# A change to a kernel

A Trainium2 kernel in Tile. Each change is traced through the code before it is run; then its result is given, and at the end why.

## The inputs

From the reference program:

~~~python
D_MODEL = 1024
BATCH = 1
SEQ = 256
DEPTH = 1
DEC_BATCH = 1
DEC_SEQ = 1024
PAST_LEN = 128
SG_HEADS = 4
SG_WIDTH = D_MODEL // 2
SG_HEAD_DIM = SG_WIDTH // SG_HEADS
SG_CHUNK = 128
GLA_HEADS = 4
GLA_K_WIDTH = D_MODEL // 4
GLA_V_WIDTH = D_MODEL // 2
GLA_DK = GLA_K_WIDTH // GLA_HEADS
GLA_DV = GLA_V_WIDTH // GLA_HEADS
GLA_CHUNK = 64
GLA_GATE_RANK = 16
GLA_GATE_NORMALIZER = 16.0
SPLIT_SIZES = (SG_WIDTH, SG_WIDTH, GLA_K_WIDTH, GLA_K_WIDTH, GLA_V_WIDTH, GLA_V_WIDTH, GLA_GATE_RANK, GLA_GATE_RANK)
SPLIT_IDX = tuple(int(i) for i in np.cumsum(SPLIT_SIZES)[:-1])
IN_COLS = int(sum(SPLIT_SIZES))
D_MIX = SG_WIDTH + GLA_V_WIDTH
D_FF = ((8 * D_MODEL // 3 + 127) // 128) * 128
CONV_WIDTH = 3
N_MOD = 6
EPS = 1e-6
kernel_name = "hymba_style_sg_gla_bidir_encoder"
_first_inputs = setup_inputs
_narrow_inputs = setup_inputs
~~~

The reference program's inputs, by name, type and shape:

~~~text
x_prompt: float32 [1, 256, 1024]
x_sample: float32 [1, 1024, 1024]
c_prompt: float32 [1, 1024]
c_sample: float32 [1, 1024]
w_ada: float32 [1, 1024, 6144]
b_ada: float32 [1, 6144]
g_pre_mix: float32 [1, 1024]
g_post_mix: float32 [1, 1024]
g_pre_ffn: float32 [1, 1024]
g_post_ffn: float32 [1, 1024]
w_in: float32 [1, 1024, 2592]
w_s: float32 [1, 4, 128, 128]
b_s: float32 [1, 4, 128]
g_vn: float32 [1, 512]
g_out_a: float32 [1, 512]
w_gf: float32 [1, 16, 256]
b_gf: float32 [1, 256]
w_gb: float32 [1, 16, 256]
b_gb: float32 [1, 256]
g_out_b: float32 [1, 512]
w_out: float32 [1, 1024, 1024]
w_up: float32 [1, 1024, 5632]
w_conv: float32 [1, 3, 5632]
b_conv: float32 [1, 5632]
w_down: float32 [1, 2816, 1024]
~~~

## The kernel

This version passes the check below.

~~~python
from contextlib import ExitStack
import concourse.bass as bass
import concourse.tile as tile
from concourse import mybir
from concourse.masks import make_identity
from concourse._compat import with_exitstack
F32 = mybir.dt.float32
F32R = mybir.dt.float32r
BF16 = mybir.dt.bfloat16
U8 = mybir.dt.uint8
AF = mybir.ActivationFunctionType
ALU = mybir.AluOpType
PSUM = bass.MemoryType.PSUM
DRAM = bass.MemoryType.DRAM
P = 128
D = 1024
KT = 8
NTOK = 1280
NT = 10
NH = 4
CH = 64
DFF = 2816
NFF = DFF // P
EPS = 1e-6
QKL_BLOCKS = ((0, 256), (256, 512), (768, 512))
@with_exitstack
def encoder_kernel(ctx: ExitStack, tc: tile.TileContext, x_prompt, x_sample, c_prompt, c_sample,
                   w_ada, b_ada, g_pre_mix, g_post_mix, g_pre_ffn, g_post_ffn, w_in, w_s, b_s,
                   g_vn, g_out_a, w_gf, b_gf, w_gb, b_gb, g_out_b, w_out, w_up, w_conv, b_conv,
                   w_down, out_p, out_s):
    nc = tc.nc
    w_ada, w_in, w_out, w_up, w_down = w_ada[0], w_in[0], w_out[0], w_up[0], w_down[0]
    def pool(name, bufs=1, side="left", space=None):
        if space is None:
            cm = tc.tile_pool(name=name, bufs=bufs, side=side, reuse_waits="tile")
        else:
            cm = tc.tile_pool(name=name, bufs=bufs, space=space)
        p = cm.__enter__()
        return p, lambda: cm.__exit__(None, None, None)
    def x_rows(t):
        return x_prompt[0, P * t:P * t + P, :] if t < 2 else x_sample[0, P * (t - 2):P * (t - 1), :]
    def out_rows(t):
        return out_p[0, P * t:P * t + P, :] if t < 2 else out_s[0, P * (t - 2):P * (t - 1), :]
    dram, dram_close = pool("scratch", space=DRAM)
    qk_d = [dram.tile([P, 2, NTOK], F32, name=f"qk_d{i}") for i in range(2)]
    vr_d = [dram.tile([NTOK, 512], F32, name=f"vr_d{i}") for i in range(2)]
    m_d = dram.tile([NTOK, D], F32, name="m_d")
    x1_d = dram.tile([NTOK, D], F32, name="x1_d")
    h2_d = dram.tile([P, KT, 640], F32, name="h2_d")
    cp, cp_close = pool("const")
    wp, wp_close = pool("wp", side="right")
    h1p, h1_close = pool("h1")
    wx, wx_close = pool("wx", side="right")
    gpa, gpa_close = pool("gpa", bufs=2, space=PSUM)
    gpb, gpb_close = pool("gpb", bufs=2, space=PSUM)
    mm, mm_close = pool("mm", bufs=4, space=PSUM)
    wstate = {"i": 0, "wx": wx, "nx": 5}
    gstate = [gpa, gpb]
    def gtile(name, shape=(P, 512)):
        gstate.reverse()
        return gstate[1].tile(list(shape), F32, tag="g", name=name)
    def wslot(name):
        i = wstate["i"]
        wstate["i"] += 1
        if i % (5 + wstate["nx"]) < 5:
            return wp.tile([P, 2, 512], F32R, tag="w", name=name, bufs=5)
        return wstate["wx"].tile([P, 2, 512], F32R, tag="w", name=name, bufs=wstate["nx"])
    def raw_tile(name):
        return wp.tile([P, 512], F32, tag="raw", name=name, bufs=3)
    def split(w, raw, eng=None):
        nc.scalar.activation(w[:, 0, :], raw, AF.Copy)
        (eng or nc.gpsimd).tensor_tensor(out=w[:, 1, :], in0=raw, in1=w[:, 0, :].bitcast(F32), op=ALU.subtract)
    def rstd_of(pl, ssq, n, scale, eps, tag):
        ms = pl.tile([P, n], F32, tag="rm_" + tag, name="ms", bufs=2)
        nc.gpsimd.tensor_scalar(ms, ssq, scale, eps, op0=ALU.mult, op1=ALU.add)
        r = pl.tile([P, n], F32, tag="rr_" + tag, name="rstd", bufs=2)
        nc.gpsimd.tensor_tensor(out=r, in0=ms, in1=mhalf.to_broadcast([P, n]) if n > 1 else mhalf, op=ALU.pow)
        return r
    nc.scalar.preload_act_table_set("natural_log_exp_and_others")
    ident = cp.tile([P, P], F32, name="ident")
    make_identity(nc, ident)
    mhalf = cp.tile([P, 1], F32, name="mhalf")
    nc.vector.memset(mhalf, -0.5)
    zcol = cp.tile([P, 16], F32, name="zcol")
    nc.vector.memset(zcol, 0.0)
    su, su_close = pool("startup", side="right")
    crt = raw_tile("craw")
    craw, craw2 = crt[0:16, 0:P], crt[0:16, P:2 * P]
    nc.sync.dma_start(craw[0:8, :], c_prompt[0].rearrange("(k p) -> k p", p=P))
    nc.sync.dma_start(craw[8:16, :], c_sample[0].rearrange("(k p) -> k p", p=P))
    rows1 = raw_tile("rows1")[0:100, 0:P]
    o = 0
    R1 = {}
    def put(name, ap, n):
        nonlocal o
        nc.scalar.dma_start(rows1[o:o + n, :], ap)
        R1[name] = o
        o += n
    r128 = lambda ap: ap.rearrange("(k p) -> k p", p=P)
    put("g_pre_mix", r128(g_pre_mix[0]), 8)
    put("b_ada", r128(b_ada[0]), 48)
    put("g_pre_ffn", r128(g_pre_ffn[0]), 8)
    put("g_post_mix", r128(g_post_mix[0]), 8)
    put("g_post_ffn", r128(g_post_ffn[0]), 8)
    put("b_s", b_s[0], 4)
    put("g_out_a", r128(g_out_a[0]), 4)
    put("g_out_b", r128(g_out_b[0]), 4)
    R1["bg"] = o
    nc.scalar.dma_start(rows1[o:o + 4, 0:64], b_gf[0].rearrange("(h d) -> h d", d=64))
    nc.scalar.dma_start(rows1[o:o + 4, 64:128], b_gb[0].rearrange("(h d) -> h d", d=64))
    o += 4
    n1 = o
    c1 = cp.tile([P, n1], F32, name="c1")
    cs = cp.tile([P, KT, 32], F32, name="cs")
    nc.vector.memset(cs, 0.0)
    csil = craw2
    nc.scalar.activation(csil, craw, AF.Exp, scale=-1.0)
    nc.vector.tensor_scalar(csil, csil, 1.0, None, op0=ALU.add)
    nc.vector.reciprocal(csil, csil)
    nc.vector.tensor_tensor(out=csil, in0=csil, in1=craw, op=ALU.mult)
    pt = gtile("pt_c")
    nc.tensor.transpose(pt[:, 0:16], csil, ident[0:16, 0:16])
    for s in range(2):
        nc.vector.tensor_copy(cs[:, :, s], pt[:, 8 * s:8 * s + 8])
    pt = gtile("pt_r1")
    nc.tensor.transpose(pt[:, 0:n1], rows1[0:n1, :], ident[0:n1, 0:n1])
    nc.vector.tensor_copy(c1, pt[:, 0:n1])
    def col(name, n):
        return c1[:, R1[name]:R1[name] + n]
    def bc2(ap, n):
        return ap.unsqueeze(2).to_broadcast([P, n, 2])
    def mod_finish(G, ps):
        mrow = raw_tile(f"mrow{G}")
        nc.scalar.activation(mrow, ps, AF.Copy)
        pt = gtile(f"pt_mod{G}", (P, 4, P))
        for j in range(4):
            nc.tensor.transpose(pt[:, j, :], mrow[:, P * j:P * j + P], ident)
        m = cp.tile([P, 16, 2], F32, name=f"modT{G}")
        nc.vector.tensor_tensor(
            out=m.rearrange("p (g j) s -> p g j s", g=4),
            in0=pt.rearrange("p j (g r) -> p g j r", g=4)[:, :, :, 0:2],
            in1=c1[:, R1["b_ada"] + 16 * G:R1["b_ada"] + 16 * G + 16].rearrange("p (g j) -> p g j", g=4)
            .unsqueeze(3).to_broadcast([P, 4, 4, 2]), op=ALU.add)
        return m
    xts = {}
    def load_x(t):
        xts[t] = su.tile([P, D], F32, tag="x", name=f"x{t}", bufs=3)
        nc.sync.dma_start(xts[t], x_rows(t))
    def prep_x(t):
        xt = xts[t]
        sq = raw_tile(f"sq{t}").bitcast(BF16)
        ssq = su.tile([P, 1], F32, tag="ssq", name=f"ssq{t}", bufs=3)
        nc.scalar.activation(sq, xt, AF.Square, accum_out=ssq)
        r = rstd_of(su, ssq, 1, 1.0 / D, EPS, "x")
        nc.vector.tensor_scalar(xt, xt, r, None, op0=ALU.mult)
    def transpose_x(t):
        xt = xts[t]
        for hf in range(2):
            pt = gtile(f"pt_x{t}_{hf}", (P, 4, P))
            for j in range(4):
                kt = 4 * hf + j
                nc.tensor.transpose(pt[:, j, :], xt[:, P * kt:P * kt + P], ident)
            c0 = P * t if t < 2 else P * ((t - 2) % 4)
            dst = xrs[t][:, 4 * hf:4 * hf + 4, c0:c0 + P]
            if hf:
                nc.scalar.activation(dst, pt, AF.Copy)
            else:
                nc.vector.tensor_copy(dst, pt)
    hh = h1p.tile([P, KT, NTOK], F32R, name="h1hi")
    hl = h1p.tile([P, KT, NTOK], F32R, name="h1lo")
    AB = cp.tile([P, KT, 2, 2], F32, name="AB")
    def prep_h1(t0, n, kt):
        s = 0 if t0 == 0 else 1
        xs = xrs[t0 // P][:, kt, 0:n]
        nc.vector.tensor_scalar(xs, xs, AB[:, kt, 1, s:s + 1], AB[:, kt, 0, s:s + 1], op0=ALU.mult, op1=ALU.add)
        hs = hh[:, kt, t0:t0 + n]
        nc.scalar.activation(hs, xs, AF.Copy)
        nc.vector.tensor_tensor(out=hl[:, kt, t0:t0 + n], in0=xs, in1=hs.bitcast(F32), op=ALU.subtract)
    def new_xr(t0):
        x = su.tile([P, KT, 512], F32, tag="xr", name=f"xr{t0}", bufs=1)
        xrs.update({t: x for t in range(t0, t0 + 4)})
    xrs = {t: x for x in [su.tile([P, KT, 256], F32, name="xr0")] for t in (0, 1)}
    new_xr(2)
    was, wqk = {}, {}
    for t in range(2, 5):
        load_x(t)
    rawl = raw_tile("rawl")[:, 0:256].rearrange("p (k c) -> p k c", k=KT)
    nc.sync.dma_start(rawl, w_in[:, 2560:2592].rearrange("(k p) c -> p k c", p=P))
    def load_kt(kt):
        was[kt] = su.tile([P, KT, 2, P], F32, tag="wa", name=f"wa{kt}", bufs=3)
        for c in range(2):
            nc.sync.dma_start(was[kt][:, :, c, :],
                              w_ada[:, D * c + P * kt:D * c + P * kt + P].rearrange("(k p) c -> p k c", p=P))
        raw = raw_tile(f"raw_qk{kt}")
        nc.sync.dma_start(raw, w_in[P * kt:P * kt + P, 1024:1536])
        wqk[kt] = wslot(f"wqk{kt}")
        split(wqk[kt], raw)
    mrows = {}
    def mod_mm(kt):
        ps = gpa.tile([P, 512], F32, tag="g", name=f"ps_mod0_{kt}")
        for k in range(KT):
            g = k % 4
            nc.tensor.matmul(ps[32 * g:32 * g + 32, 0:256], cs[:, k, :], was[kt][:, k].rearrange("p a c -> p (a c)"),
                             start=(k < 4), stop=(k >= 4))
        mrow = mrows[kt] = raw_tile(f"mrow0_{kt}")[:, 0:256]
        nc.scalar.activation(mrow, ps[:, 0:256], AF.Copy)
    def mod_tr(kt):
        mrow = mrows[kt]
        pt = gpa.tile([P, 512], F32, tag="g", name=f"pt_mod0_{kt}")
        for c in range(2):
            nc.tensor.transpose(pt[:, P * c:P * c + P], mrow[:, P * c:P * c + P], ident)
        ab = AB[:, kt]
        nc.vector.tensor_reduce(out=ab, in_=pt[:, 0:256].rearrange("p (c g r) -> p c r g", c=2, g=4)[:, :, 0:2, :],
                                op=ALU.add, axis=mybir.AxisListType.X)
        bcol = c1[:, R1["b_ada"] + kt:R1["b_ada"] + kt + 9:8]
        nc.vector.tensor_tensor(out=ab, in0=ab, in1=bcol.unsqueeze(2).to_broadcast([P, 2, 2]), op=ALU.add)
        gcol = c1[:, R1["g_pre_mix"] + kt:R1["g_pre_mix"] + kt + 1]
        nc.vector.tensor_scalar(ab[:, 1, :], ab[:, 1, :], 1.0, gcol, op0=ALU.add, op1=ALU.mult)
    wl = []
    for kh in range(2):
        w = wslot(f"wl{kh}")
        src = rawl[:, 4 * kh:4 * kh + 4, :].unsqueeze(2).to_broadcast([P, 4, 4, 32])
        v = lambda i: w[:, i, :].rearrange("p (k r c) -> p k r c", k=4, r=4)
        nc.scalar.activation(v(0), src, AF.Copy)
        nc.vector.tensor_tensor(out=v(1), in0=src, in1=v(0).bitcast(F32), op=ALU.subtract)
        wl.append(w)
    load_kt(0)
    for t in range(2, 5):
        prep_x(t)
    load_x(5)
    load_kt(1)
    prep_x(5)
    transpose_x(2)
    mod_mm(0)
    transpose_x(3)
    mod_tr(0)
    for t in range(4, 6):
        transpose_x(t)
    sg, sg_close = pool("sg")
    L = sg.tile([P, NTOK], F32R, name="L")
    def mm3(ps, pairs, mids):
        n = len(pairs)
        for i, (st, mv) in enumerate(pairs):
            for f in mids.get(i, ()):
                f()
            nc.tensor.matmul(ps, st, mv, start=(i == 0), stop=(i == n - 1))
    def qk_step(acc, kt):
        for t0, n, ct, ps in acc:
            if ct == 0:
                st = [wl[kt // 4][:, i, P * (kt % 4):P * (kt % 4) + P] for i in range(2)]
            else:
                st = [wqk[kt][:, i, P * (ct - 1):P * ct] for i in range(2)]
            for i, (w, h) in enumerate(((0, hh), (0, hl), (1, hh))):
                nc.tensor.matmul(ps, st[w], h[:, kt, t0:t0 + n], start=(kt == 0 and i == 0),
                                 stop=(kt == KT - 1 and i == 2), skip_group_check=True)
    def qk_done(acc):
        for t0, n, ct, ps in acc:
            if ct == 0:
                nc.scalar.activation(L[0:96, t0:t0 + n], ps[0:96], AF.Copy)
                nc.vector.tensor_tensor(out=L[32:64, t0:t0 + n], in0=ps[32:64],
                                        in1=L[32:64, t0:t0 + n].bitcast(F32), op=ALU.subtract)
            else:
                isq = ct < 3
                ev = sg.tile([P, 512], F32, tag="ev", name=f"ev{t0}_{ct}", bufs=2)
                nc.scalar.activation(ev[:, 0:n], ps, AF.Copy, scale=0.125 if isq else 1.0)
                nc.sync.dma_start(qk_d[(ct - 1) % 2][:, 0 if isq else 1, t0:t0 + n], ev[:, 0:n])
    def mtile(name):
        return mm.tile([P, 512], F32, tag="mm", name=name)
    acc = [(256, 512, ct, mtile(f"ps_qkS0_{ct}") if ct < 4 else gpb.tile([P, 512], F32, tag="g", name="ps_qkS0_4"))
           for ct in range(5)]
    for kt in range(KT):
        if kt + 2 < KT:
            load_kt(kt + 2)
        prep_h1(256, 512, kt)
        if kt + 1 < KT:
            mod_mm(kt + 1)
        qk_step(acc[:3], kt)
        if kt + 1 < KT:
            mod_tr(kt + 1)
        qk_step(acc[3:], kt)
        if kt in (1, 2):
            load_x(kt - 1)
        if kt in (3, 4):
            prep_x(kt - 3)
        if kt in (4, 5):
            transpose_x(kt - 4)
        if kt > 4:
            load_x(kt + 1)
    for kt in range(KT):
        prep_h1(0, 256, kt)
    qk_done(acc)
    new_xr(6)
    for t in range(6, 9):
        prep_x(t)
    load_x(9)
    prep_x(9)
    acc = [(0, 256, ct, (mtile(f"ps_qkP_{ct}") if ct < 4 else gpb.tile([P, 512], F32, tag="g", name="ps_qkP_4"))[:, 0:256])
           for ct in range(5)]
    for kt in range(KT):
        qk_step(acc, kt)
        if kt % 2 == 1:
            transpose_x(6 + kt // 2)
    for kt in range(KT):
        prep_h1(768, 512, kt)
    qk_done(acc)
    su_close()
    mo, mo_close = pool("mod", side="right")
    wgr = raw_tile("wgr")[0:96, :].rearrange("p (h c) -> p h c", h=NH)
    wg = sg.tile([96, NH, P], F32R, name="wg")
    nc.vector.memset(wgr, 0.0)
    for r in range(3):
        nc.scalar.dma_start(wgr[32 * r:32 * r + 16, :, 0:64], w_gf[0].rearrange("r (h d) -> r h d", d=64))
        nc.scalar.dma_start(wgr[32 * r + 16:32 * r + 32, :, 64:128], w_gb[0].rearrange("r (h d) -> r h d", d=64))
    nc.vector.tensor_copy(wg, wgr)
    nc.vector.tensor_tensor(out=wg[64:96], in0=wgr[64:96], in1=wg[64:96].bitcast(F32), op=ALU.subtract)
    gvn = sg.tile([P, 512], F32, name="gvn")
    nc.scalar.dma_start(gvn, g_vn.to_broadcast([P, 512]))
    wsr = raw_tile("wsr").rearrange("p (h c) -> p h c", h=NH)
    nc.scalar.dma_start(wsr, w_s[0].rearrange("h i j -> i h j"))
    wsT = sg.tile([P, NH, P], F32, name="wsT")
    mods, mwa = {}, {}
    msteps = [(G, k) for G in (1, 2) for k in range(KT)]
    def mod_load(i):
        G, k = msteps[i]
        mwa[i] = mo.tile([P, 2048], F32, tag="wa", name=f"wa{G}_{k}", bufs=3)
        nc.sync.dma_start(mwa[i], w_ada[P * k:P * k + P, 2048 * G:2048 * G + 2048])
    def mod_step(i):
        G, k = msteps[i]
        if k == 0:
            mods[G] = mtile(f"ps_mod{G}")
        w = mwa.pop(i)
        for g in range(4):
            nc.tensor.matmul(mods[G][32 * g:32 * g + 32, :], cs[:, k, :], w[:, 512 * g:512 * g + 512],
                             start=(k == 0), stop=(k == KT - 1))
        if i + 3 < len(msteps):
            mod_load(i + 3)
        if k == KT - 1:
            mods[G] = mod_finish(G, mods[G])
    for i in range(3):
        mod_load(i)
    mi = 0
    acc = [(768, 512, ct, mtile(f"ps_qkS1_{ct}") if ct < 3 else gpb.tile([P, 512], F32, tag="g", name=f"ps_qkS1_{ct}"))
           for ct in range(5)]
    for kt in range(KT):
        qk_step(acc, kt)
        if kt in (2, 4, 6):
            mod_step(mi)
            mi += 1
    qk_done(acc)
    pt = gtile("pt_ws", (P, NH, P))
    for h in range(NH):
        nc.tensor.transpose(pt[:, h, :], wsr[:, h, :], ident)
    nc.vector.tensor_copy(wsT, pt)
    def load_one(name, kt, ca, cb):
        raw = raw_tile(f"raw_{name}{kt}")
        nc.sync.dma_start(raw[:, 0:256], w_in[P * kt:P * kt + P, ca:ca + 256])
        nc.sync.dma_start(raw[:, 256:512], w_in[P * kt:P * kt + P, cb:cb + 256])
        w = wslot(f"w_{name}{kt}")
        split(w, raw, nc.vector if name == "a0" or kt % 2 else None)
        return w
    def group_mm(t, ws, name, mids):
        ps = mm.tile([P, 512], F32, tag="mm", name=f"ps_{name}{t}")
        ops = []
        for kt in range(KT):
            a, b = hh[:, kt, P * t:P * t + P], hl[:, kt, P * t:P * t + P]
            ops += [(a, ws[kt][:, 0, :]), (a, ws[kt][:, 1, :]), (b, ws[kt][:, 0, :])]
        mm3(ps, ops, mids)
        return ps
    def group_a(p, t, ws, mids):
        ps = group_mm(t, ws, f"ga{p}_", mids)
        vr = sg.tile([P, 512], F32, tag="ev", name=f"vr{p}_{t}", bufs=2)
        e = sg.tile([P, 256], F32, tag="er", name=f"er{p}_{t}", bufs=2)
        nc.scalar.activation(e, ps[:, 256:512], AF.Exp, scale=-1.0)
        nc.scalar.activation(vr[:, 0:256], ps[:, 0:256], AF.Copy)
        nc.scalar.activation(e, e, AF.Ln, bias=1.0)
        nc.scalar.activation(e, e, AF.Exp, scale=-1.0)
        nc.vector.tensor_tensor(out=vr[:, 256:512], in0=ps[:, 256:512], in1=e, op=ALU.mult)
        nc.sync.dma_start(vr_d[p][P * t:P * t + P, :], vr)
    sgs = {}
    def group_b(p, t, ws, mids):
        ps = group_mm(t, ws, f"gb{p}_", mids)
        pv = ps.rearrange("p (a h c) -> p a h c", a=2, h=2)
        st = sg.tile([P, 2, 6], F32, tag="bst", name="bst", bufs=2)
        mv = sg.tile([P, 2, 2], F32, tag="mv", name="mv", bufs=2)
        for i in range(2):
            nc.vector.bn_stats(st[:, i, :], pv[:, 1, i, :])
        for i in range(2):
            nc.vector.bn_aggr(mv[:, i, :], st[:, i, :])
        ua = sg.tile([P, 2, 2, P], F32, tag="ev", name="ua", bufs=2)
        u = ua[:, 0]
        nc.scalar.activation(u, pv[:, 0], AF.Copy)
        r = rstd_of(sg, mv[:, :, 1], 2, 1.0, EPS, "v")
        vn = sg.tile([P, 2, P], F32, tag="er", name="vn", bufs=2)
        for i in range(2):
            nc.vector.tensor_scalar(vn[:, i, :], pv[:, 1, i, :], mv[:, i, 0:1], r[:, i:i + 1],
                                    op0=ALU.subtract, op1=ALU.mult)
        sgs[(p, t)] = (ua, vn)
    def sg_mix(p, t):
        ua, vn = sgs.pop((p, t))
        u, a = ua[:, 0], ua[:, 1]
        mx = gtile(f"mx{p}_{t}")
        for i in range(2):
            nc.tensor.matmul(mx[:, P * i:P * i + P], wsT[:, 2 * p + i, :], vn[:, i, :], start=True, stop=True)
        nc.vector.tensor_tensor(out=a, in0=mx[:, 0:256].rearrange("p (h c) -> p h c", h=2),
                                in1=gvn[:, 256 * p:256 * p + 256].rearrange("p (h c) -> p h c", h=2), op=ALU.mult)
        ssq = sg.tile([P, 2], F32, tag="assq", name="assq", bufs=2)
        for i in range(2):
            bs = R1["b_s"] + 2 * p + i
            nc.vector.scalar_tensor_tensor(out=a[:, i, :], in0=a[:, i, :], scalar=c1[:, bs:bs + 1], in1=u[:, i, :],
                                           op0=ALU.add, op1=ALU.mult)
            nc.scalar.activation(vn[:, i, :], a[:, i, :], AF.Square, accum_out=ssq[:, i:i + 1])
        r = rstd_of(sg, ssq, 2, 1.0 / P, EPS, "a")
        for i in range(2):
            nc.gpsimd.tensor_scalar(a[:, i, :], a[:, i, :], r[:, i:i + 1], 0.0, op0=ALU.mult, op1=ALU.add)
        nc.sync.dma_start(m_d[P * t:P * t + P, 256 * p:256 * p + 256], a.rearrange("p h c -> p (h c)"))
    ga = wo = pm = None
    RING = 6
    def gla_setup():
        nonlocal smask, mask, T, scT, St, bdqs, klp
        smask = ga.tile([P, 256], F32, name="smask")
        nc.vector.memset(smask, 1.0)
        sm3 = smask.rearrange("p (c t) -> p c t", t=CH)
        nc.vector.memset(sm3[0:64, :, 0:1], 0.0)
        nc.vector.memset(sm3[64:128, :, CH - 1:CH], 0.0)
        mf = ga.tile([P, P], F32, name="mf")
        nc.gpsimd.memset(mf, 1.0)
        for half in range(2):
            rows = mf[64 * half:64 * half + 64]
            nc.gpsimd.affine_select(out=rows[:, 0:64], in_=rows[:, 0:64], compare_op=ALU.is_ge, fill=0.0,
                                    base=0, pattern=[[1, 64]], channel_multiplier=-1)
            nc.gpsimd.affine_select(out=rows[:, 64:128], in_=rows[:, 64:128], compare_op=ALU.is_ge, fill=0.0,
                                    base=0, pattern=[[-1, 64]], channel_multiplier=1)
        mask = ga.tile([P, P], U8, name="mask")
        nc.vector.tensor_copy(mask, mf)
        T = ga.tile([P, 2, P], F32, name="T")
        nc.gpsimd.memset(T, 0.0)
        scT = [ga.tile([P, 2, P], F32, name=f"scT{i}") for i in range(RING)]
        St = ga.tile([P, 4 * RING, P], F32, name="St")
        bdqs = [ga.tile([P, 4, P], F32, name=f"bdq{i}") for i in range(2)]
        klp = ga.tile([P, 4, P], F32, name="klp")
        for z in scT + bdqs + [klp]:
            nc.gpsimd.memset(z, 0.0)
    smask = mask = T = scT = St = bdqs = klp = None
    hst, pst, qds = {}, {}, {}
    def s0(n):
        h, i = n // 5, (n % 5 + 1) % 5
        p, hr = h // 2, 64 * (h % 2)
        t0 = 256 * i
        if n % 5 == 0:
            hst[h] = ga.tile([P, 20], F32, tag="dec", name=f"dec{h}", bufs=2)
        dec = hst[h]
        qd = qds[n] = ga.tile([P, 256], F32, tag="qd", name=f"qd{h}_{i}", bufs=8)
        qk = ga.tile([P, 2, 256], F32, tag="qk", name=f"qk{h}_{i}", bufs=2)
        for d in range(2):
            nc.sync.dma_start(qk[64 * d:64 * d + 64], qk_d[p][hr:hr + 64, :, t0:t0 + 256])
        z = gtile(f"z{h}_{i}")
        z = z[:, 0:256]
        nc.tensor.matmul(z, wg[:, h, :], L[0:96, t0:t0 + 256], start=True, stop=True)
        bg = c1[:, R1["bg"] + h:R1["bg"] + h + 1]
        az = ga.tile([P, 256], F32, tag="az", name="az", bufs=1)
        nc.scalar.activation(az, z, AF.Abs, bias=bg)
        g = ga.tile([P, 256], F32, tag="gg", name="gg", bufs=1)
        nc.vector.tensor_scalar(g, z, bg, 0.0, op0=ALU.add, op1=ALU.min)
        nc.scalar.activation(az, az, AF.Exp, scale=-1.0)
        nc.scalar.activation(az, az, AF.Ln, bias=1.0)
        nc.gpsimd.tensor_tensor(out=g, in0=g, in1=az, op=ALU.subtract)
        b = ga.tile([P, 256], F32, tag="b", name="b", bufs=1)
        nc.vector.tensor_tensor_scan(b[0:64], smask[0:64], g[0:64], 0.0, op0=ALU.mult, op1=ALU.add)
        nc.vector.tensor_tensor_scan(b[64:128, ::-1], smask[64:128, ::-1], g[64:128, ::-1], 0.0,
                                     op0=ALU.mult, op1=ALU.add)
        b3 = b.rearrange("p (c t) -> p c t", t=CH)
        g3 = g.rearrange("p (c t) -> p c t", t=CH)
        bl = ga.tile([P, 4], F32, tag="bl", name="bl", bufs=2)
        for d in range(2):
            rs = slice(64 * d, 64 * d + 64)
            nc.vector.tensor_copy(bl[rs], b3[rs, :, CH - 1] if d == 0 else b3[rs, :, 0])
        kd = ga.tile([P, 256], F32, tag="kd", name="kd", bufs=2)
        nc.scalar.activation(kd, b, AF.Exp, scale=-1.0 / 16)
        eb = ga.tile([P, 256], F32, tag="az", name="eb", bufs=1)
        nc.scalar.activation(eb, b, AF.Exp, scale=1.0 / 16)
        nc.vector.tensor_tensor(out=g3, in0=bl.unsqueeze(2).to_broadcast([P, 4, CH]), in1=b3, op=ALU.subtract)
        nc.scalar.activation(dec[:, 4 * i:4 * i + 4], bl, AF.Exp, scale=1.0 / 16)
        nc.gpsimd.tensor_tensor(out=kd, in0=qk[:, 1, :], in1=kd, op=ALU.mult)
        nc.gpsimd.tensor_tensor(out=qd, in0=qk[:, 0, :], in1=eb, op=ALU.mult)
        kl = ga.tile([P, 256], F32, tag="kl", name="kl", bufs=2)
        nc.scalar.activation(kl, g, AF.Exp, scale=1.0 / 16)
        nc.gpsimd.tensor_tensor(out=kl, in0=qk[:, 1, :], in1=kl, op=ALU.mult)
        qd3 = qd.rearrange("p (c t) -> p c t", t=CH)
        bdq = bdqs[n % 2]
        for d in range(2):
            rs = slice(64 * d, 64 * d + 64)
            nc.scalar.activation(bdq[rs, :, 64 * d:64 * d + 64], qd3[rs], AF.Copy)
        pst[n] = (kd, kl)
    def s1(n):
        h, i = n // 5, (n % 5 + 1) % 5
        p = h // 2
        kd, kl = pst.pop(n)
        bdq = bdqs[n % 2]
        v = ga.tile([P, 2, P], F32, tag="v", name=f"v{h}_{i}", bufs=7)
        nc.sync.dma_start(v, vr_d[p][256 * i:256 * i + 256, P * (h % 2):P * (h % 2) + P]
                          .rearrange("(t p) c -> p t c", p=P))
        sk = gtile(f"sc{h}_{i}", (P, 4, P))
        sc, pk = sk[:, 0:2], sk[:, 2:4]
        for c in range(4):
            r0 = 64 * (c % 2)
            nc.tensor.matmul(sc[r0:r0 + 64, c // 2, :], kd[:, 64 * c:64 * c + 64], bdq[:, c, :], start=True, stop=True)
        for j in range(2):
            nc.tensor.transpose(pk[:, j, :], kl[:, P * j:P * j + P], ident)
        nc.vector.copy_predicated(T, mask.unsqueeze(1).to_broadcast([P, 2, P]), sc)
        for d in range(2):
            rs = slice(64 * d, 64 * d + 64)
            nc.gpsimd.tensor_tensor(out=scT[n % RING][rs, :, 64 * d:64 * d + 64], in0=T[rs, :, 0:64],
                                    in1=T[rs, :, 64:128], op=ALU.add)
        kl4 = klp.rearrange("p (t e) c -> p t e c", e=2)
        for d in range(2):
            rs = slice(64 * d, 64 * d + 64)
            nc.vector.tensor_copy(kl4[rs, :, d, :], pk[rs])
        pst[n] = v
    def slot(n, j):
        return (4 * n + j) % (4 * RING)
    def s2(n):
        h, i = n // 5, (n % 5 + 1) % 5
        dec = hst[h]
        v = pst[n]
        ds = gtile(f"ds{h}_{i}", (P, 4, P))
        for c in range(4):
            nc.tensor.matmul(ds[:, c, :], klp[:, c, :], v[:, c // 2, :], start=True, stop=True)
        with tc.high_priority():
            if i < 2:
                nc.gpsimd.memset(St[0:64, slot(n, 0), :], 0.0)
            if i in (0, 4):
                nc.gpsimd.memset(St[64:128, slot(n, 3), :], 0.0)
            lo = 1 if i < 2 else 0
            if lo == 0 and n % RING == 0:
                nc.scalar.activation(St[64:128, slot(n, -1), :], ds[64:128, 0, :], AF.Copy)
                lo = 1
            nc.scalar.activation(St[64:128, slot(n, lo - 1):slot(n, 3), :], ds[64:128, lo:4, :], AF.Copy)
            for c in range(3 if i in (0, 4) else 4):
                nc.vector.scalar_tensor_tensor(out=St[0:64, slot(n, c + 1), :], in0=St[0:64, slot(n, c), :],
                                               scalar=dec[0:64, 4 * i + c:4 * i + c + 1], in1=ds[0:64, c, :],
                                               op0=ALU.mult, op1=ALU.add)
            if i in (0, 4):
                first = n if i == 0 else n - 3
                for c in range(4 * (n - first) + 2, 0, -1):
                    ci = 4 * (i - (n - first)) + c
                    nc.vector.scalar_tensor_tensor(out=St[64:128, slot(first, c - 1), :],
                                                   in0=St[64:128, slot(first, c), :],
                                                   scalar=dec[64:128, ci:ci + 1],
                                                   in1=St[64:128, slot(first, c - 1), :],
                                                   op0=ALU.mult, op1=ALU.add)
    def s3(h, i):
        p, n = h // 2, 5 * h + (i - 1) % 5
        v, qd = pst.pop(n), qds.pop(n)
        ro = 256 + P * (h % 2)
        sr = ga.tile([P, 2, P], F32, tag="sr", name=f"sr{h}_{i}", bufs=2)
        nc.sync.dma_start(sr, vr_d[p][256 * i:256 * i + 256, ro:ro + P].rearrange("(t p) c -> p t c", p=P))
        op = gtile(f"o{h}_{i}")
        op = op[:, 0:256].rearrange("p (t c) -> p t c", t=2)
        ssq = ga.tile([P, 2], F32, tag="ossq", name="ossq", bufs=2)
        ob = ga.tile([P, 2, P], F32, tag="ob", name="ob", bufs=2)
        for j in range(2):
            nc.tensor.matmul(op[:, j, :], scT[n % RING][:, j, :], v[:, j, :], start=True, stop=False,
                             skip_group_check=True)
            for e in range(2):
                c = 2 * j + e
                nc.tensor.matmul(op[64 * e:64 * e + 64, j, :], qd[:, 64 * c:64 * c + 64], St[:, slot(n, c), :],
                                 start=False, stop=(e == 1), skip_group_check=True)
        for j in range(2):
            nc.scalar.activation(ob[:, j, :], op[:, j, :], AF.Square, accum_out=ssq[:, j:j + 1])
        nc.vector.tensor_tensor(out=sr, in0=op, in1=sr, op=ALU.mult)
        r = rstd_of(ga, ssq, 2, 1.0 / P, EPS, "o")
        for j in range(2):
            nc.gpsimd.tensor_scalar(ob[:, j, :], sr[:, j, :], r[:, j:j + 1], 0.0, op0=ALU.mult, op1=ALU.add)
        nc.sync.dma_start(m_d[256 * i:256 * i + 256, 512 + P * h:512 + P * h + P].rearrange("(t p) c -> p t c", p=P), ob)
    groups = (("a0", 1536, 2048), ("a1", 1792, 2304), ("b0", 0, 512), ("b1", 256, 768))
    wts = {}
    def load_w(gi, kt):
        name, ca, cb = groups[gi]
        wts[(gi, kt)] = load_one(name, kt, ca, cb)
    wos = {}
    def load_wo(kt, n):
        gcol = col("g_out_a", 4)[:, kt:kt + 1] if kt < 4 else col("g_out_b", 4)[:, kt - 4:kt - 3]
        raw = raw_tile(f"raw_wo{kt}_{n}")
        nc.sync.dma_start(raw, w_out[P * kt:P * kt + P, 512 * n:512 * n + 512])
        if 2 * kt + n < 11:
            w = wo.tile([P, 2, 512], F32R, name=f"wo{kt}_{n}")
        else:
            w = wx.tile([P, 2, 512], F32R, tag="w", name=f"wo{kt}_{n}", bufs=5)
        nc.scalar.activation(w[:, 0, :], raw, AF.Copy, scale=gcol)
        nc.vector.scalar_tensor_tensor(out=w[:, 1, :], in0=raw, scalar=gcol, in1=w[:, 0, :].bitcast(F32),
                                       op0=ALU.mult, op1=ALU.subtract)
        wos[(kt, n)] = w
    mts, x1s = {}, {}
    def load_m(t, pl):
        mts[t] = pl.tile([P, D], F32, tag="m", name=f"m{t}", bufs=1)
        nc.sync.dma_start(mts[t], m_d[P * t:P * t + P, :])
    def transposed(src, name):
        pts = []
        for hf in range(2):
            pt = gtile(f"pt_{name}_{hf}", (P, 4, P))
            for j in range(4):
                kt = 4 * hf + j
                nc.tensor.transpose(pt[:, j, :], src[:, P * kt:P * kt + P], ident)
            pts.append(pt)
        return pts
    def prep_m(t, pl):
        m = mts[t]
        mh = pl.tile([P, KT, P], F32R, tag="mh", name=f"mh{t}", bufs=1)
        ml = pl.tile([P, KT, P], F32R, tag="ml", name=f"ml{t}", bufs=1)
        for hf, pt in enumerate(transposed(m, f"m{t}")):
            ks = slice(4 * hf, 4 * hf + 4)
            nc.scalar.activation(mh[:, ks, :], pt, AF.Copy)
            nc.vector.tensor_tensor(out=ml[:, ks, :], in0=pt, in1=mh[:, ks, :].bitcast(F32), op=ALU.subtract)
        mts[t] = (mh, ml)
    for kt in range(KT):
        load_w(0, kt)
    for g in range(4 * NT):
        gi, t = g // NT, g % NT
        mids = {}
        def at(i, fn):
            mids.setdefault(i, []).append(fn)
        if g == 7:
            mo_close()
            ga, ga_close = pool("gla", side="right")
            gla_setup()
        if 0 <= g - 8 < 20:
            at(0, lambda: s0(g - 8))
        if g > 20:
            at(23, lambda: sg_mix((g - 1) // NT - 2, (g - 1) % NT))
        for h in range(NH):
            for i in range(5):
                if g - 5 * h == 15 + (i - 1) % 5:
                    at(16, lambda h=h, i=i: s3(h, i))
        if 0 <= g - 10 < 20:
            at(18, lambda: s2(g - 10))
        if 0 <= g - 9 < 20:
            at(21, lambda: s1(g - 9))
        if g == 35:
            ga_close()
            wo, wo_close = pool("wo", side="right")
            pm, pm_close = pool("pm", side="right")
        if g >= 36:
            for kt in range(2 * (g - 36), 2 * (g - 36) + 2):
                for n in range(2):
                    if 2 * kt + n < 11:
                        load_wo(kt, n)
        if g == 36:
            load_m(0, pm)
        ws = [wts[(gi, kt)] for kt in range(KT)]
        if gi < 2:
            group_a(gi, t, ws, mids)
        else:
            group_b(gi - 2, t, ws, mids)
        for _ in range(2):
            if g < 7 and mi < len(msteps):
                mod_step(mi)
                mi += 1
        if t == NT - 1 and gi < 3:
            for kt in range(KT):
                load_w(gi + 1, kt)
    prep_m(0, pm)
    for i in range(11, 16):
        load_wo(i // 2, i % 2)
    def mix_mm(t, mids):
        mh, ml = mts.pop(t)
        ys = [mm.tile([P, 512], F32, tag="mm", name=f"y{t}_{n}") for n in range(2)]
        for kt in range(KT):
            for n in range(2):
                nc.tensor.matmul(ys[n], mh[:, kt, :], wos[(kt, n)][:, 0, :], start=(kt == 0), stop=False)
                nc.tensor.matmul(ys[n], mh[:, kt, :], wos[(kt, n)][:, 1, :], start=False, stop=False)
            for n in range(2):
                nc.tensor.matmul(ys[n], ml[:, kt, :], wos[(kt, n)][:, 0, :], start=False, stop=(kt == KT - 1))
            for f in mids.get(kt, ()):
                f()
        return ys
    ys0 = mix_mm(0, {0: [lambda: sg_mix(1, NT - 1)]})
    sg_close()
    h1_close()
    h2p, h2_close = pool("h2")
    tx, tx_close = pool("mixout")
    Gbc = tx.tile([P, 2, D], F32, name="G1")
    def gate_bcast(dst, gate, gname, new_ps):
        gc = cp.tile([P, KT, 2], F32, tag="gc", name="gc", bufs=2)
        nc.vector.tensor_tensor(out=gc, in0=gate, in1=bc2(col(gname, 8), 8), op=ALU.mult)
        for s in range(2):
            for hf in range(2):
                pt = new_ps(f"pt_{gname}{s}{hf}")
                for j in range(4):
                    kt = 4 * hf + j
                    nc.tensor.matmul(pt[:, j, :], gc[:, kt, s:s + 1].to_broadcast([P, P]), ident, start=True, stop=True)
                nc.vector.tensor_copy(dst[:, s, 512 * hf:512 * hf + 512].rearrange("p (j c) -> p j c", j=4), pt)
    A2 = cp.tile([P, KT, 2], F32, name="A2")
    nc.vector.scalar_tensor_tensor(out=A2, in0=mods[2][:, 0:8, :], scalar=1.0, in1=bc2(col("g_pre_ffn", 8), 8),
                                   op0=ALU.add, op1=ALU.mult)
    B2 = mods[1][:, 8:16, :]
    HC = 644
    h2 = h2p.tile([P, 2, KT, HC], F32R, name="h2_0")
    halo = cp.tile([P, 2, KT, 1], F32R, name="halo")
    z16 = zcol.rearrange("p (a b) -> p a b", a=2).unsqueeze(3)
    for cc in (0, 257, 258):
        nc.scalar.activation(h2[:, :, :, cc:cc + 1], z16, AF.Copy)
    def mix_out(t, ys):
        s = 0 if t < 2 else 1
        xt = tx.tile([P, D], F32, tag="x", name=f"xb{t}", bufs=1)
        nc.sync.dma_start(xt, x_rows(t))
        x1 = tx.tile([P, D], F32, tag="x1", name=f"x1_{t}", bufs=2)
        ssq = tx.tile([P, 2], F32, tag="ssq", name="yssq", bufs=2)
        for n in range(2):
            nc.scalar.activation(x1[:, 512 * n:512 * n + 512], ys[n], AF.Square, accum_out=ssq[:, n:n + 1])
        s1_ = tx.tile([P, 1], F32, tag="s1", name="s1", bufs=2)
        nc.gpsimd.tensor_tensor(out=s1_, in0=ssq[:, 0:1], in1=ssq[:, 1:2], op=ALU.add)
        r = rstd_of(tx, s1_, 1, 1.0 / D, EPS, "y")
        for n in range(2):
            cs_ = slice(512 * n, 512 * n + 512)
            nc.vector.scalar_tensor_tensor(out=x1[:, cs_], in0=ys[n], scalar=r, in1=Gbc[:, s, cs_],
                                           op0=ALU.mult, op1=ALU.mult)
        nc.vector.tensor_tensor(out=x1, in0=x1, in1=xt, op=ALU.add)
        nc.sync.dma_start(x1_d[P * t:P * t + P, :], x1)
        if t > 5:
            return
        s2_ = tx.tile([P, 1], F32, tag="s2", name="s2", bufs=2)
        nc.scalar.activation(xt, x1, AF.Square, accum_out=s2_)
        r = rstd_of(tx, s2_, 1, 1.0 / D, EPS, "z")
        nc.vector.tensor_scalar(x1, x1, r, None, op0=ALU.mult)
        x1s[t] = x1
    def prep_h2(t, halves):
        s = 0 if t < 2 else 1
        for hf in range(2):
            pt = gtile(f"pt_h2_{t}_{hf}", (P, 4, P))
            for j in range(4):
                nc.tensor.transpose(pt[:, j, :], halves[hf][:, P * j:P * j + P], ident)
            for j in range(4):
                kt = 4 * hf + j
                nc.vector.tensor_scalar(pt[:, j, :], pt[:, j, :], A2[:, kt, s:s + 1], B2[:, kt, s:s + 1],
                                        op0=ALU.mult, op1=ALU.add)
            ks = slice(4 * hf, 4 * hf + 4)
            for tt, c0, n, j0 in h2_dst(t):
                dh, dl, src = h2[:, 0, ks, c0:c0 + n], h2[:, 1, ks, c0:c0 + n], pt[:, :, j0:j0 + n]
                nc.scalar.activation(dh, src, AF.Copy)
                nc.vector.tensor_tensor(out=dl, in0=src, in1=dh.bitcast(F32), op=ALU.subtract)
    blk_now = [0]
    def h2_dst(t):
        if blk_now[0] == 0:
            if t == 5:
                return [(t, 643, 1, 0)]
            return [(t, 1 + P * t if t < 2 else 259 + P * (t - 2), P, 0)]
        return [(t, 1 + P * (t - 5), P, 0)]
    load_m(1, tx)
    load_m(2, pm)
    gate_bcast(Gbc, mods[1][:, 0:8, :], "g_post_mix", lambda n: gtile(n, (P, 4, P)))
    prep_m(1, tx)
    mix_out(0, ys0)
    for t in range(1, NT):
        mids = {}
        if t + 1 < NT:
            mids[3] = [lambda: prep_m(t + 1, pm if t % 2 else tx)]
            if t + 2 < NT:
                mids[3].append(lambda: load_m(t + 2, tx if t % 2 else pm))
        if 0 < t <= 6:
            mids[7] = [lambda: prep_h2(t - 1, (x1s[t - 1][:, 0:512], x1s[t - 1][:, 512:1024]))]
        mix_out(t, mix_mm(t, mids))
    nc.scalar.activation(halo, h2[:, :, :, 642:643].bitcast(F32), AF.Copy)
    rows2 = tx.tile([P, 2, P], F32, name="rows2")
    nc.vector.memset(rows2, 0.0)
    nc.scalar.dma_start(rows2[0:44, 0, :], r128(b_conv[0]))
    nc.scalar.dma_start(rows2[44:88, 0, :], r128(w_conv[0, 0]))
    nc.scalar.dma_start(rows2[0:44, 1, :], r128(w_conv[0, 1]))
    nc.scalar.dma_start(rows2[44:88, 1, :], r128(w_conv[0, 2]))
    c2 = cp.tile([P, 4, 44], F32, name="c2")
    pt = gtile("pt_r2")
    for i in range(2):
        nc.tensor.transpose(pt[:, 128 * i:128 * i + 128], rows2[:, i, :], ident)
    nc.vector.tensor_copy(c2.rearrange("p (i a) c -> p i a c", i=2),
                          pt[:, 0:256].rearrange("p (i c) -> p i c", i=2)[:, :, 0:88].rearrange("p i (a c) -> p i a c", a=2))
    tx_close()
    pm_close()
    wo_close()
    wx_close()
    mm_close()
    gpb_close()
    gstate[:] = [gpa, gpa]
    ff, ff_close = pool("ff", side="right")
    gg, gg_close = pool("g")
    fp, fp_close = pool("fp", bufs=3, space=PSUM)
    Gbc2 = ff.tile([P, 2, D], F32, name="G2")
    gate_bcast(Gbc2, mods[2][:, 8:16, :], "g_post_ffn", lambda n: gtile(n, (P, 4, P)))
    def fslot(name):
        return wp.tile([P, 2, 512], F32R, tag="w", name=name, bufs=5)
    for blk in range(2):
        if blk == 0:
            cols, bank = 644, (322, 322)
            toff = [0, 128, 258, 386, 514]
        else:
            cols, bank = 642, (322, 320)
            toff = [P * j for j in range(5)]
        nv = cols - 2
        gts = []
        for f in range(NFF):
            accs = []
            for half in range(2):
                fi = f + NFF * half
                ps = fp.tile([P, 2, 512], F32, tag="f", name=f"up{blk}_{fi}")
                ws = []
                for kh in range(2):
                    raw = raw_tile(f"raw_up{blk}_{fi}_{kh}")
                    nc.sync.dma_start(raw.rearrange("p (k c) -> p k c", k=4),
                                      w_up[512 * kh:512 * kh + 512, P * fi:P * fi + P].rearrange("(k p) c -> p k c", p=P))
                    w = fslot(f"wu{blk}_{fi}_{kh}")
                    split(w, raw)
                    ws.append(w)
                outs = [ps[:, 0, 512 - bank[0]:512], ps[:, 1, 0:bank[1]]]
                cr = [slice(0, bank[0]), slice(bank[0], cols)]
                for kt in range(KT):
                    w = ws[kt // 4]
                    sth, stl = (w[:, i, P * (kt % 4):P * (kt % 4) + P] for i in range(2))
                    for b_ in range(2):
                        nc.tensor.matmul(outs[b_], sth, h2[:, 0, kt, cr[b_]], start=(kt == 0), stop=False)
                        nc.tensor.matmul(outs[b_], sth, h2[:, 1, kt, cr[b_]], start=False, stop=False)
                    for b_ in range(2):
                        nc.tensor.matmul(outs[b_], stl, h2[:, 0, kt, cr[b_]], start=False, stop=(kt == KT - 1))
                o0 = 512 - bank[0]
                u = ps.rearrange("p a b -> p (a b)")[:, o0:o0 + cols]
                acc = ff.tile([P, 642], F32, tag=f"acc{half}", name=f"acc{half}", bufs=1)
                cc = lambda i: c2[:, i, fi:fi + 1]
                nc.scalar.activation(acc[:, 0:nv], u[:, 1:1 + nv], AF.Identity, scale=cc(2), bias=cc(0))
                nc.vector.scalar_tensor_tensor(out=acc[:, 0:nv], in0=u[:, 0:nv], scalar=cc(1), in1=acc[:, 0:nv],
                                               op0=ALU.mult, op1=ALU.add)
                nc.vector.scalar_tensor_tensor(out=acc[:, 0:nv], in0=u[:, 2:2 + nv], scalar=cc(3), in1=acc[:, 0:nv],
                                               op0=ALU.mult, op1=ALU.add)
                accs.append(acc)
            ag, av = accs[0][:, 0:nv], accs[1][:, 0:nv]
            nc.scalar.activation(ag, ag, AF.Silu)
            nc.vector.tensor_tensor(out=av, in0=ag, in1=av, op=ALU.mult)
            gt = gg.tile([P, 2, 642], F32R, tag=f"g{f}", name=f"g{blk}_{f}", bufs=1)
            nc.scalar.activation(gt[:, 0, 0:nv], av, AF.Copy)
            nc.vector.tensor_tensor(out=gt[:, 1, 0:nv], in0=av, in1=gt[:, 0, 0:nv].bitcast(F32), op=ALU.subtract)
            gts.append(gt)
        if blk == 0:
            nc.scalar.activation(h2[:, :, :, 0:1], halo.bitcast(F32), AF.Copy)
            nc.scalar.activation(h2[:, :, :, 641:642], z16, AF.Copy)
            blk_now[0] = 1
        def next_h2(t):
            xh = [ff.tile([P, 642], F32, tag=f"acc{q}", name=f"xh{t}_{q}", bufs=1)[:, 0:512] for q in range(2)]
            sq2 = ff.tile([P, 2], F32, tag="sq2", name=f"sq2_{t}", bufs=1)
            jk = ff.tile([P, 512], BF16, tag="junk", name=f"junkh{t}", bufs=1)
            for q in range(2):
                nc.sync.dma_start(xh[q], x1_d[P * t:P * t + P, 512 * q:512 * q + 512])
                nc.scalar.activation(jk, xh[q], AF.Square, accum_out=sq2[:, q:q + 1])
            s1_ = ff.tile([P, 1], F32, tag="s1", name="s1h", bufs=2)
            nc.gpsimd.tensor_tensor(out=s1_, in0=sq2[:, 0:1], in1=sq2[:, 1:2], op=ALU.add)
            r = rstd_of(ff, s1_, 1, 1.0 / D, EPS, "h")
            for q in range(2):
                nc.vector.tensor_scalar(xh[q], xh[q], r, None, op0=ALU.mult)
            return xh
        y0 = ff.tile([P, 5, 512], F32, tag="y0", name=f"y0_{blk}", bufs=1)
        ssq = ff.tile([P, 5, 2], F32, tag="ssq", name=f"fssq{blk}", bufs=1)
        junk = ff.tile([P, 512], BF16, tag="junk", name=f"junk{blk}", bufs=1)
        KS = 3
        pend = None
        for n in range(2):
            pss = [fp.tile([P, 2, 512], F32, tag="f", name=f"dn{blk}_{n}_{i}") for i in range(3)]
            yv = [pss[j // 2][:, j % 2, :] for j in range(5)]
            def load_dn(k):
                raw = raw_tile(f"raw_dn{blk}_{n}_{k}")
                nc.sync.dma_start(raw, w_down[P * k:P * k + P, 512 * n:512 * n + 512])
                w = fslot(f"wd{blk}_{n}_{k}")
                split(w, raw)
                return w
            def down(j, k, w):
                a, b = (gts[k][:, i, toff[j]:toff[j] + P] for i in range(2))
                nc.tensor.matmul(yv[j], a, w[:, 0, :], start=(k == 0), stop=False)
                nc.tensor.matmul(yv[j], a, w[:, 1, :], start=False, stop=False)
                nc.tensor.matmul(yv[j], b, w[:, 0, :], start=False, stop=(k == NFF - 1))
            for k in range(NFF - KS):
                w = load_dn(k)
                if blk == 0 and n == 0 and k >= 3 and k % 2 == 1 and k < 15:
                    if pend:
                        prep_h2(*pend)
                    t = 5 + (k - 3) // 2
                    pend = (t, next_h2(t)) if t < NT else None
                for j in range(5):
                    down(j, k, w)
            last = [load_dn(k) for k in range(NFF - KS, NFF)]
            if n == 1:
                xo, y1 = [], []
                for j in range(5):
                    t = 5 * blk + j
                    xo.append(gg.tile([P, 1284], F32, tag=f"g{3 + j}", name=f"xo{t}", bufs=1))
                    nc.sync.dma_start(xo[j][:, 0:D], x1_d[P * t:P * t + P, :])
                    y1.append(gg.tile([P, 1284], F32, tag=f"g{8 + j}", name=f"y1_{t}", bufs=1))
            for j in range(5):
                t = 5 * blk + j
                s = 0 if t < 2 else 1
                if j % 2 == 0:
                    for i, w in enumerate(last):
                        for jj in range(j, min(j + 2, 5)):
                            down(jj, NFF - KS + i, w)
                yd = y0[:, j, :] if n == 0 else y1[j][:, 0:512]
                nc.scalar.activation(junk, yv[j], AF.Square, accum_out=ssq[:, j, n:n + 1])
                nc.vector.tensor_tensor(out=yd, in0=yv[j], in1=Gbc2[:, s, 512 * n:512 * n + 512], op=ALU.mult)
                if n == 0:
                    continue
                s1_ = ff.tile([P, 1], F32, tag="s1", name="s1", bufs=2)
                nc.gpsimd.tensor_tensor(out=s1_, in0=ssq[:, j, 0:1], in1=ssq[:, j, 1:2], op=ALU.add)
                r = rstd_of(ff, s1_, 1, 1.0 / D, EPS, "f")
                for q, yy in enumerate((y0[:, j, :], yd)):
                    xs = xo[j][:, 512 * q:512 * q + 512]
                    nc.vector.scalar_tensor_tensor(out=xs, in0=yy, scalar=r, in1=xs, op0=ALU.mult, op1=ALU.add)
                    nc.sync.dma_start(out_rows(t)[:, 512 * q:512 * q + 512], xs)
    for close in (fp_close, gpa_close, gg_close, ff_close, h2_close, wp_close, cp_close, dram_close):
        close()
_INS = ["x_prompt", "x_sample", "c_prompt", "c_sample", "w_ada", "b_ada", "g_pre_mix", "g_post_mix", "g_pre_ffn",
        "g_post_ffn", "w_in", "w_s", "b_s", "g_vn", "g_out_a", "w_gf", "b_gf", "w_gb", "b_gb", "g_out_b", "w_out",
        "w_up", "w_conv", "b_conv", "w_down"]
_OUTS = [((1, 256, 1024), "float32"), ((1, 1024, 1024), "float32")]
def kernel(**inputs):
    import numpy as _np
    import concourse.bacc as _bacc
    import concourse.tile as _tile
    from concourse import mybir as _mybir
    from concourse.bass_utils import run_bass_kernel_spmd as _run
    nc = _bacc.Bacc("TRN2", target_bir_lowering=False, num_devices=1)
    arrays, args = {}, []
    for name in _INS:
        a = _np.ascontiguousarray(inputs[name])
        arrays[f"in_{name}_dram"] = a
        args.append(nc.dram_tensor(f"in_{name}_dram", a.shape, _mybir.dt.from_np(a.dtype), kind="ExternalInput").ap())
    for i, (shape, dtype) in enumerate(_OUTS):
        dt = _mybir.dt.from_np(_np.dtype(dtype))
        args.append(nc.dram_tensor(f"out_{i}_dram", shape, dt, kind="ExternalOutput").ap())
    with _tile.TileContext(nc) as tc, tc.manual_schedule(engines={_mybir.EngineType.PE}):
        encoder_kernel(tc, *args)
    r = _run(nc, [arrays], core_ids=[0])
    return tuple(r.results[0][f"out_{i}_dram"] for i in range(len(_OUTS)))
~~~

## The check

Each version is built for the chip and then run in the instruction-level simulator with its race detector on. The run must end, and the outputs must be finite and agree with the reference within bounds. A version can fail by a data race, a semaphore race, a deadlock, NaN or inf, wrong values, a read of memory that it has not written, or a refusal by the build. The simulator fills memory that was never written with NaN and refuses most reads of bytes that still belong to an earlier tile. Tile gives a tile its slot at its first write; tiles of one tag take their slots in the order in which the code first writes them, while other ready work may be reordered; a deadlock over slots is found when the kernel is built.

## Change 1, to the kernel above

~~~diff
--- before.py
+++ after.py
@@ -52,13 +52,13 @@
     h1p, h1_close = pool("h1")
     wx, wx_close = pool("wx", side="right")
     gpa, gpa_close = pool("gpa", bufs=2, space=PSUM)
-    gpb, gpb_close = pool("gpb", bufs=2, space=PSUM)
-    mm, mm_close = pool("mm", bufs=4, space=PSUM)
+    gpb, gpb_close = pool("gpb", bufs=3, space=PSUM)
+    mm, mm_close = pool("mm", bufs=3, space=PSUM)
     wstate = {"i": 0, "wx": wx, "nx": 5}
-    gstate = [gpa, gpb]
+    gstate = [gpa, gpb, gpa, gpb, gpb]
     def gtile(name, shape=(P, 512)):
-        gstate.reverse()
-        return gstate[1].tile(list(shape), F32, tag="g", name=name)
+        gstate.append(gstate.pop(0))
+        return gstate[-1].tile(list(shape), F32, tag="g", name=name)
     def wslot(name):
         i = wstate["i"]
         wstate["i"] += 1
@@ -266,7 +266,7 @@
                 nc.sync.dma_start(qk_d[(ct - 1) % 2][:, 0 if isq else 1, t0:t0 + n], ev[:, 0:n])
     def mtile(name):
         return mm.tile([P, 512], F32, tag="mm", name=name)
-    acc = [(256, 512, ct, mtile(f"ps_qkS0_{ct}") if ct < 4 else gpb.tile([P, 512], F32, tag="g", name="ps_qkS0_4"))
+    acc = [(256, 512, ct, mtile(f"ps_qkS0_{ct}") if ct < 3 else gpb.tile([P, 512], F32, tag="g", name=f"ps_qkS0_{ct}"))
            for ct in range(5)]
     for kt in range(KT):
         if kt + 2 < KT:
@@ -294,7 +294,7 @@
         prep_x(t)
     load_x(9)
     prep_x(9)
-    acc = [(0, 256, ct, (mtile(f"ps_qkP_{ct}") if ct < 4 else gpb.tile([P, 512], F32, tag="g", name="ps_qkP_4"))[:, 0:256])
+    acc = [(0, 256, ct, (mtile(f"ps_qkP_{ct}") if ct < 3 else gpb.tile([P, 512], F32, tag="g", name=f"ps_qkP_{ct}"))[:, 0:256])
            for ct in range(5)]
     for kt in range(KT):
         qk_step(acc, kt)
@@ -663,7 +663,7 @@
         load_wo(i // 2, i % 2)
     def mix_mm(t, mids):
         mh, ml = mts.pop(t)
-        ys = [mm.tile([P, 512], F32, tag="mm", name=f"y{t}_{n}") for n in range(2)]
+        ys = [mtile(f"y{t}_0"), gpb.tile([P, 512], F32, tag="g", name=f"y{t}_1")]
         for kt in range(KT):
             for n in range(2):
                 nc.tensor.matmul(ys[n], mh[:, kt, :], wos[(kt, n)][:, 0, :], start=(kt == 0), stop=False)
@@ -673,6 +673,7 @@
             for f in mids.get(kt, ()):
                 f()
         return ys
+    gstate[:] = [gpa, gpa, gpb]
     ys0 = mix_mm(0, {0: [lambda: sg_mix(1, NT - 1)]})
     sg_close()
     h1_close()
@@ -778,7 +779,7 @@
     wx_close()
     mm_close()
     gpb_close()
-    gstate[:] = [gpa, gpa]
+    gstate[:] = [gpa]
     ff, ff_close = pool("ff", side="right")
     gg, gg_close = pool("g")
     fp, fp_close = pool("fp", bufs=3, space=PSUM)
~~~

### Trace

1. The diff, hunk by hunk.
 - Pools: `gpb` goes from 2 to 3 slots of tag "g", `mm` from 4 to 3 slots of tag "mm". `gstate` becomes a five-entry rotation over `gpa` and `gpb`, and `gtile` rotates it by popping the front.
 - qkS0 accumulators: ct 0..2 in `mm`, ct 3 and 4 in `gpb`.
 - qkP accumulators: the same split, sliced `[:, 0:256]`.
 - `mix_mm`: `ys[0]` from `mm`, `ys[1]` from `gpb`.
 - Before `ys0`: `gstate[:] = [gpa, gpa, gpb]`.
 - After the mixing phase: `gstate[:] = [gpa]`.

2. PSUM space. Each tile is [128, 512] fp32, which is 2 KiB per partition and so one bank. Before: 2 + 2 + 4 = 8 banks. After: 2 + 3 + 3 = 8. The Trainium skill's PSUM page gives 8 banks per partition, so the sum is exact. Later `mm` and `gpb` are closed, which frees 6 banks, and `fp` takes 3 slots of 2 banks while `gpa` keeps 2: again 8. Space is not a fault.

3. The rotation. `gstate.append(gstate.pop(0))` followed by `gstate[-1]` returns the old front. The calls give gpa, gpb, gpa, gpb, gpb, and repeat. With `[gpa, gpa, gpb]` they give gpa, gpa, gpb. With `[gpa]` the pop and append return gpa each time. The list never empties, and `gpb` is absent once it is closed. The name `mtile` used in `mix_mm` is defined well before.

4. qkS0. Could the `gpb` accumulators starve `gtile`? Accumulators ct 3 and 4 are first written at kt = 0 and held until `qk_done(acc)`. Two of three `gpb` slots are held and one stays free. In the loop `mod_mm` and `mod_tr` use `gpa` directly. `transpose_x(0)` and `transpose_x(1)` call `gtile` four times; each tile is written by four transposes and drained by one copy on ScalarE or VectorE, which does not depend on later PE work. One `gpb` slot and two `gpa` slots carry that. The three `mm` slots hold ct 0, 1 and 2, and nothing else asks for `mm` inside this loop. `mod_mm(kt)` takes its tile with `gpa.tile`, not `mtile`. This phase closes.

5. qkP. The tiles are requested after `qk_done` of qkS0, which reads all five old accumulators and lets their slots go. ct 0..2 take the three `mm` slots, and ct 3 and 4 take two `gpb` slots. `transpose_x(6 + kt // 2)` at odd kt uses `gtile` with one `gpb` slot left. No `mm` request stands between the first `qk_step` and `qk_done(acc)`. This closes as well.

6. qkS1, a block the diff does not touch:
 `acc = [(768, 512, ct, mtile(f"ps_qkS1_{ct}") if ct < 3 else gpb.tile(...`
 Its ct 0, 1 and 2 are in `mm`, and ct 3 and 4 in `gpb`. With four `mm` slots that left one over. With three it leaves none.
 In the loop:
 `qk_step(acc, kt)` then `if kt in (2, 4, 6): mod_step(mi)`.
 At kt = 2, mi = 0, so `msteps[0]` is (1, 0) and k == 0. The line `mods[G] = mtile(f"ps_mod{G}")` asks for a fourth tile of tag "mm".

7. Can that fourth tile get a slot? Slots by hand:
 - kt = 0: `qk_step` writes ps_qkS1_0, ps_qkS1_1 and ps_qkS1_2 with `start=(kt == 0 and i == 0)`. The three `mm` slots are taken once qkP's tiles are gone.
 - kt = 1, and kt = 2 up to `qk_step`: more accumulation into the same three.
 - kt = 2, `mod_step(0)`: the first write of ps_mod1 is `nc.tensor.matmul(mods[G][32 * g:32 * g + 32, :], cs[:, k, :], ...)`. It needs a free "mm" slot, and all three belong to ps_qkS1_0..2.
 - Those are released only after their last accessors, the ScalarE and VectorE reads in `qk_done(acc)`. These reads need the accumulation through kt = 7 with `stop=(kt == KT - 1 and i == 2)`.

8. Might the PE run `qk_step` for kt = 3..7 ahead of the blocked matmul? The context is opened with `tc.manual_schedule(engines={_mybir.EngineType.PE})`, so the PE keeps the order in which the code writes its instructions. The ps_mod1 matmul stands before `qk_step(acc, 3)`. It waits for the release of an accumulator, the release waits for `qk_done`, and `qk_done` waits for matmuls behind the blocked one. That is a cycle. It does not depend on timing, because all three tiles are first written at kt = 0, two trips before the request.

9. Could another line lift the cycle? `mtile` passes no `bufs`, so tag "mm" has exactly the pool's three slots. `mod_step` has no branch to another pool. `qk_done(acc)` stands after the loop. The accumulators are all live from kt = 0 to `qk_done(acc)`, so none can share a slot. Nothing closes it. The two `gpb` accumulators play no part, since ps_mod1 comes only from `mm`.

10. The groups that follow, briefly. At g = 0..6 one `mm` slot holds ps_mod1 or ps_mod2 and two remain for `group_mm`, whose tiles are drained by ScalarE and VectorE. The `mod_finish` tiles use `gtile`. This would have worked.

11. `mix_mm`, briefly. `ys[0]` takes an `mm` slot and `ys[1]` a `gpb` slot. `mix_out(t, ...)` drains y_t, while within the call `transposed` wants two `gtile` tiles and `prep_h2` two more. With ys of two successive t live, `mm` has three slots and `gpb` three, so at least one `gpb` slot stays for `gtile`. `ys[1]` keeps shape and dtype, so its readers stay legal.

12. Weighing. Space, rotation, qkS0, qkP and `mix_mm` all close. The fault met first is the one in steps 6 to 8: `mm` shrinks to three, while the untouched qkS1 block holds three and then asks for a fourth in the middle of the accumulation. It is certain on every schedule with the PE in code order, and the expectation is that slot allocation finds the cycle while the kernel is built. The forecast is a deadlock.

Verdict before the run: it deadlocks (chance of passing: 4 in 100).

### Result

The version deadlocked.

~~~text
DeadlockException: Deadlock detected!
Tile ps_mod1_992 (needed by I-993, InstMatmult from kernel.py::333) is waiting for a slot of tag 'mm' of pool 'mm' (bufs=3); all of that tag's slots are held by ps_qkS1_0_942, ps_qkS1_1_943, ps_qkS1_2_944.
Tile wa1_3_997 (needed by I-998, InstDMACopy from kernel.py::326) is waiting for a slot of tag 'wa' of pool 'mod' (bufs=3); all of that tag's slots are held by wa1_0_936, wa1_1_938, wa1_2_940.
Tile raw_a05_1136 (needed by I-1137, InstDMACopy from kernel.py::356) is waiting for a slot of tag 'raw' of pool 'wp' (bufs=3); all of that tag's slots are held by raw_a03_1124, raw_a04_1130, wsr_933.
Tile w_a03_1127 (needed by I-1128, InstActivation from kernel.py::71) is waiting for a slot of tag 'w' of pool 'wp' (bufs=5); all of that tag's slots are held by w_a00_1109, w_a01_1115, w_a02_1121, wl0_141, wl1_144.
If the tiles on a line above must be live at the same time, raise bufs= for their tag or give some of them another tag.
  line 932, in kernel: with _tile.TileContext(nc) as tc, tc.manual_schedule(engines={_mybir.EngineType.PE}):
~~~

## Trying a fix

Steps 6 to 8 already found it: `ps_mod1_992` waits at line 333 for tag 'mm' (bufs=3), held by `ps_qkS1_0_942` to `ps_qkS1_2_944`. One slot must stay free at `mod_step(0)`; `gpb` has its third slot unused here.

~~~diff
--- before.py
+++ after.py
@@ -340,5 +340,5 @@
         mod_load(i)
     mi = 0
-    acc = [(768, 512, ct, mtile(f"ps_qkS1_{ct}") if ct < 3 else gpb.tile([P, 512], F32, tag="g", name=f"ps_qkS1_{ct}"))
+    acc = [(768, 512, ct, mtile(f"ps_qkS1_{ct}") if ct < 2 else gpb.tile([P, 512], F32, tag="g", name=f"ps_qkS1_{ct}"))
            for ct in range(5)]
     for kt in range(KT):
~~~

The accumulators of qkS1 now take two `mm` slots and all three `gpb` slots, so `ps_mod1` gets the third `mm` slot. No `gtile` call stands in that loop; `pt_ws` comes after `qk_done`. The pools still total 8 banks. In the groups, the mod tile leaves two `mm` slots. The remaining risk is a fault that the deadlock hid in the mixing phase, where `y{t}_1` shares `gpb` with `gtile`; the counts there leave one slot, so a pass is likely. Chance of passing: 90 in 100.

The patched version passed the check.

The pass confirms that `ct < 2` cures the fault: `ps_mod1` finds a free `mm` slot, and the mixing phase, which the deadlock had hidden, passes too. It was not run on a chip. No hunk was tested alone, so none is proven by itself. The patch gives up the spare `gpb` slot while the qkS1 accumulators are live. Taking `mods[G]` from `gpb` is another place to mend, not run.

## Why change 1 failed

The rule comes from the message: a tile waits while all slots of its tag are held. With PE kept in written order, a tile first written by PE in the middle of an accumulation therefore needs a slot of its tag besides those that the open accumulators hold. Before the change, `bufs=4` on `mm` left that slot beside the three tiles of the untouched qkS1 block.

On a chip. The build stops while the instructions are being ordered, so no program exists and nothing reaches a chip.

The trace in hindsight. Steps 6 to 8 decided it, and they hold. The build stopped before any run of the failing version, so that result did not test steps 10 and 11. The patched version keeps the same pools, rotation and `mix_mm`, and its pass supports both closures. Step 10's "This would have worked" was run only in the patched version, whose groups use the same `mm` slots.

To carry over. When a pool loses a slot, count the live tiles in each block that draws on its tag, including blocks the diff leaves alone and helpers such as `mod_step` called inside an open accumulation on an engine kept in code order.
